# Output phase, second block: the high-part split of the last four w_out row blocks moves from GpSimd to ScalarE

A Trainium2 kernel in raw Bass, reviewed for correctness before it was run.

## The reference

~~~python
import jax, jax.numpy as jnp
from jax import lax
import numpy as np
D_MODEL = 1024
BATCH = 1
SEQ = 2048
DEPTH = 1
D_MIX = D_MODEL
D_RG = D_MIX // 2
D_ML = D_MIX - D_RG
RG_BLOCKS = 8
RG_BLOCK_DIM = D_RG // RG_BLOCKS
RG_C = 8.0
ML_HEADS = 4
ML_HEAD_DIM = D_ML // ML_HEADS
ML_CHUNK = 64
CONV_WIDTH = 4
D_FF = 4 * D_MODEL
EPS = 1e-6
SPLIT_SIZES = (D_RG, D_RG, D_ML, D_ML, D_ML, D_ML, ML_HEADS, ML_HEADS)
D_IN = sum(SPLIT_SIZES)
kernel_name = "hymba_rglru_mlstm_sandwich_layer"
def rmsnorm(x, g):
    xf = x.astype(jnp.float32)
    y = xf * lax.rsqrt(jnp.mean(xf * xf, axis=-1, keepdims=True) + EPS) * g.astype(jnp.float32)
    return y.astype(x.dtype)
def causal_depthwise_conv(x, w, b):
    c = x.shape[-1]
    y = lax.conv_general_dilated(
        x, w[:, None, :].astype(x.dtype), window_strides=(1,),
        padding=[(CONV_WIDTH - 1, 0)], dimension_numbers=("NWC", "WIO", "NWC"),
        feature_group_count=c)
    return y + b.astype(x.dtype)
def rg_lru(x, gate_r_w, gate_r_b, gate_i_w, gate_i_b, lam):
    bsz, s, _ = x.shape
    xf = x.astype(jnp.float32)
    xb = xf.reshape(bsz, s, RG_BLOCKS, RG_BLOCK_DIM)
    r = jax.nn.sigmoid(jnp.einsum("bsgi,gij->bsgj", xb, gate_r_w.astype(jnp.float32)).reshape(bsz, s, D_RG)
                       + gate_r_b.astype(jnp.float32))
    i = jax.nn.sigmoid(jnp.einsum("bsgi,gij->bsgj", xb, gate_i_w.astype(jnp.float32)).reshape(bsz, s, D_RG)
                       + gate_i_b.astype(jnp.float32))
    log_a = -RG_C * r * jax.nn.softplus(-lam.astype(jnp.float32))
    a = jnp.exp(log_a)
    b_in = jnp.sqrt(-jnp.expm1(2.0 * log_a)) * (i * xf)
    def combine(c1, c2):
        a1, b1 = c1
        a2, b2 = c2
        return a1 * a2, a2 * b1 + b2
    _, h = lax.associative_scan(combine, (a, b_in), axis=1)
    return h
def mlstm_chunkwise(q, k, v, log_i, log_f):
    bsz, s, nh, dh = q.shape
    L = ML_CHUNK
    nc = s // L
    to_chunks = lambda t: t.reshape(bsz, nc, L, nh, dh).transpose(0, 3, 1, 2, 4)
    q = to_chunks(q) * (dh ** -0.5)
    k = to_chunks(k)
    v = to_chunks(v)
    log_i = log_i.reshape(bsz, nc, L, nh).transpose(0, 3, 1, 2)
    log_f = log_f.reshape(bsz, nc, L, nh).transpose(0, 3, 1, 2)
    bcum = jnp.cumsum(log_f, axis=-1)
    b_last = bcum[..., -1]
    w = b_last[..., None] - bcum + log_i
    m_loc = jnp.max(w, axis=-1)
    kw = jnp.exp(w - m_loc[..., None])
    c_loc = jnp.einsum("bhcl,bhcld,bhcle->bhcde", kw, k, v)
    n_loc = jnp.einsum("bhcl,bhcld->bhcd", kw, k)
    def step(carry, inp):
        c_st, n_st, m_st = carry
        c_l, n_l, m_l, bl = inp
        m_new = jnp.maximum(bl + m_st, m_l)
        s_old = jnp.exp(bl + m_st - m_new)
        s_new = jnp.exp(m_l - m_new)
        c_new = s_old[..., None, None] * c_st + s_new[..., None, None] * c_l
        n_new = s_old[..., None] * n_st + s_new[..., None] * n_l
        return (c_new, n_new, m_new), (c_st, n_st, m_st)
    init = (jnp.zeros((bsz, nh, dh, dh), jnp.float32),
            jnp.zeros((bsz, nh, dh), jnp.float32),
            jnp.zeros((bsz, nh), jnp.float32))
    xs = (c_loc.transpose(2, 0, 1, 3, 4), n_loc.transpose(2, 0, 1, 3),
          m_loc.transpose(2, 0, 1), b_last.transpose(2, 0, 1))
    _, (c_prev, n_prev, m_prev) = lax.scan(step, init, xs)
    c_prev = c_prev.transpose(1, 2, 0, 3, 4)
    n_prev = n_prev.transpose(1, 2, 0, 3)
    m_prev = m_prev.transpose(1, 2, 0)
    d_mat = bcum[..., :, None] - bcum[..., None, :] + log_i[..., None, :]
    causal = jnp.tril(jnp.ones((L, L), dtype=bool))
    d_mat = jnp.where(causal, d_mat, -jnp.inf)
    inter_log = bcum + m_prev[..., None]
    m_s = jnp.maximum(inter_log, jnp.max(d_mat, axis=-1))
    p = jnp.exp(d_mat - m_s[..., None])
    scores = jnp.einsum("bhcsd,bhcjd->bhcsj", q, k) * p
    inter_w = jnp.exp(inter_log - m_s)
    num = (jnp.einsum("bhcsj,bhcje->bhcse", scores, v)
           + inter_w[..., None] * jnp.einsum("bhcsd,bhcde->bhcse", q, c_prev))
    den = jnp.sum(scores, axis=-1) + inter_w * jnp.einsum("bhcsd,bhcd->bhcs", q, n_prev)
    h = num / jnp.maximum(jnp.abs(den), jnp.exp(-m_s))[..., None]
    return h.transpose(0, 2, 3, 1, 4).reshape(bsz, s, nh, dh)
def hybrid_mixer(u, w_in, rg_conv_w, rg_conv_b, rg_gate_r_w, rg_gate_r_b, rg_gate_i_w, rg_gate_i_b,
                 rg_lambda, ml_conv_w, ml_conv_b, ml_igate_b, ml_fgate_b, rg_out_gain, ml_out_gain, w_out):
    bsz, s, _ = u.shape
    proj = jnp.einsum("bsd,de->bse", u, w_in.astype(u.dtype))
    idx = np.cumsum(SPLIT_SIZES)[:-1].tolist()
    rg_x, rg_gate, ml_q, ml_k, ml_v, ml_o, ml_i, ml_f = jnp.split(proj, idx, axis=-1)
    rg_xc = causal_depthwise_conv(rg_x, rg_conv_w, rg_conv_b)
    h_rg = rg_lru(rg_xc, rg_gate_r_w, rg_gate_r_b, rg_gate_i_w, rg_gate_i_b, rg_lambda)
    y_rg = rmsnorm(h_rg * jax.nn.gelu(rg_gate.astype(jnp.float32)), rg_out_gain)
    qk = jax.nn.silu(causal_depthwise_conv(jnp.concatenate([ml_q, ml_k], axis=-1), ml_conv_w, ml_conv_b))
    q, k = jnp.split(qk.astype(jnp.float32), 2, axis=-1)
    hd = (bsz, s, ML_HEADS, ML_HEAD_DIM)
    log_i = ml_i.astype(jnp.float32) + ml_igate_b.astype(jnp.float32)
    log_f = jax.nn.log_sigmoid(ml_f.astype(jnp.float32) + ml_fgate_b.astype(jnp.float32))
    h_ml = mlstm_chunkwise(q.reshape(hd), k.reshape(hd), ml_v.astype(jnp.float32).reshape(hd), log_i, log_f)
    h_ml = jax.nn.sigmoid(ml_o.astype(jnp.float32)).reshape(hd) * h_ml
    y_ml = rmsnorm(h_ml, ml_out_gain.reshape(ML_HEADS, ML_HEAD_DIM)).reshape(bsz, s, D_ML)
    y = jnp.concatenate([y_rg, y_ml], axis=-1).astype(u.dtype)
    return jnp.einsum("bse,ed->bsd", y, w_out.astype(u.dtype))
def setup_inputs(seed: int = 0) -> dict:
    key = jax.random.key(seed)
    ks = jax.random.split(key, 24)
    f32 = jnp.float32
    nrm = lambda k, shape, scale: jax.random.normal(k, shape, f32) * scale
    gain = lambda k, shape: 1.0 + 0.02 * jax.random.normal(k, shape, f32)
    u = jax.random.uniform(ks[9], (DEPTH, D_RG), f32, 0.9, 0.999)
    p = u ** (1.0 / RG_C)
    rg_lambda = jnp.log(p) - jnp.log1p(-p)
    ml_fgate_b = jnp.linspace(3.0, 6.0, ML_HEADS, dtype=f32)[None, :] + nrm(ks[13], (DEPTH, ML_HEADS), 0.1)
    return {
        "x": jax.random.normal(ks[0], (BATCH, SEQ, D_MODEL), f32),
        "pre_mix_gain": gain(ks[1], (DEPTH, D_MODEL)),
        "w_in": nrm(ks[2], (DEPTH, D_MODEL, D_IN), D_MODEL ** -0.5),
        "rg_conv_w": nrm(ks[3], (DEPTH, CONV_WIDTH, D_RG), CONV_WIDTH ** -0.5),
        "rg_conv_b": nrm(ks[4], (DEPTH, D_RG), 0.02),
        "rg_gate_r_w": nrm(ks[5], (DEPTH, RG_BLOCKS, RG_BLOCK_DIM, RG_BLOCK_DIM), RG_BLOCK_DIM ** -0.5),
        "rg_gate_r_b": nrm(ks[6], (DEPTH, D_RG), 0.02),
        "rg_gate_i_w": nrm(ks[7], (DEPTH, RG_BLOCKS, RG_BLOCK_DIM, RG_BLOCK_DIM), RG_BLOCK_DIM ** -0.5),
        "rg_gate_i_b": nrm(ks[8], (DEPTH, D_RG), 0.02),
        "rg_lambda": rg_lambda,
        "ml_conv_w": nrm(ks[10], (DEPTH, CONV_WIDTH, 2 * D_ML), CONV_WIDTH ** -0.5),
        "ml_conv_b": nrm(ks[11], (DEPTH, 2 * D_ML), 0.02),
        "ml_igate_b": nrm(ks[12], (DEPTH, ML_HEADS), 0.1),
        "ml_fgate_b": ml_fgate_b,
        "rg_out_gain": gain(ks[14], (DEPTH, D_RG)),
        "ml_out_gain": gain(ks[15], (DEPTH, D_ML)),
        "w_out": nrm(ks[16], (DEPTH, D_MIX, D_MODEL), D_MIX ** -0.5),
        "post_mix_gain": gain(ks[17], (DEPTH, D_MODEL)),
        "pre_mlp_gain": gain(ks[18], (DEPTH, D_MODEL)),
        "mlp_w_up": nrm(ks[19], (DEPTH, D_MODEL, D_FF), D_MODEL ** -0.5),
        "mlp_w_down": nrm(ks[20], (DEPTH, D_FF, D_MODEL), D_FF ** -0.5),
        "post_mlp_gain": gain(ks[21], (DEPTH, D_MODEL)),
    }
def reference(x, pre_mix_gain, w_in, rg_conv_w, rg_conv_b, rg_gate_r_w, rg_gate_r_b, rg_gate_i_w,
              rg_gate_i_b, rg_lambda, ml_conv_w, ml_conv_b, ml_igate_b, ml_fgate_b, rg_out_gain,
              ml_out_gain, w_out, post_mix_gain, pre_mlp_gain, mlp_w_up, mlp_w_down, post_mlp_gain):
    h = x
    for l in range(DEPTH):
        u = rmsnorm(h, pre_mix_gain[l])
        mix = hybrid_mixer(u, w_in[l], rg_conv_w[l], rg_conv_b[l], rg_gate_r_w[l], rg_gate_r_b[l],
                           rg_gate_i_w[l], rg_gate_i_b[l], rg_lambda[l], ml_conv_w[l], ml_conv_b[l],
                           ml_igate_b[l], ml_fgate_b[l], rg_out_gain[l], ml_out_gain[l], w_out[l])
        h = h + rmsnorm(mix, post_mix_gain[l])
        v = rmsnorm(h, pre_mlp_gain[l])
        ff = jnp.square(jax.nn.relu(jnp.einsum("bsd,df->bsf", v, mlp_w_up[l].astype(v.dtype))))
        ff = jnp.einsum("bsf,fd->bsd", ff, mlp_w_down[l].astype(v.dtype))
        h = h + rmsnorm(ff, post_mlp_gain[l])
    return h
_drawn_inputs = setup_inputs
def setup_inputs(seed=0):
    import zlib
    import numpy as np
    out = dict(_drawn_inputs(seed))
    spreads = {}
    factors = {'rg_gate_r_b': 8.0,
     'rg_gate_i_b': 8.0,
     'ml_conv_b': 6.159,
     'ml_igate_b': 200.0,
     'rg_out_gain': 94.843,
     'ml_out_gain': 83.651,
     'post_mix_gain': 10.297,
     'pre_mlp_gain': 41.835,
     'post_mlp_gain': 55.589}
    for name, (base, spread) in spreads.items():
        noise = np.random.default_rng([zlib.crc32(name.encode()), seed]).standard_normal(out[name].shape)
        drawn = base * np.exp(spread * noise) if base else spread * noise
        out[name] = __import__('jax').numpy.asarray(drawn.astype(out[name].dtype))
    for name, factor in factors.items():
        out[name] = (out[name] * factor).astype(out[name].dtype)
    return out
~~~

## The kernel before

This version passed the check below.

Parts that the change does not touch are left out, as marked.

~~~python
import math
from contextlib import ExitStack
import concourse.bass as bass
from concourse import mybir
F32 = mybir.dt.float32
F32R = mybir.dt.float32r
ALU = mybir.AluOpType
ACT = mybir.ActivationFunctionType
ds = bass.ds
P = 128
D = 1024
SEQ = 2048
KT = D // P
NG = 4
CHUNK = 128
TILE = 512
NT = SEQ // TILE
CPT = TILE // CHUNK
NC = SEQ // CHUNK
STEPS = NG * NT
DFF = 4096
EPS = 1e-6
HD = 128
BIG = 1.0e30
SQRT_2_PI = math.sqrt(2.0 / math.pi)
LOG_SQRT_EPS = 0.5 * math.log(EPS)
EXP_CAP = 43.0
UNITS = ("q", "k", "v", "x", "o", "g")
W_COL = {"x": 0, "g": 512, "q": 1024, "k": 1536, "v": 2048, "o": 2560, "if": 3072}
K_ML_CONV, K_RG_CONV, K_QB, K_KB, K_XB, K_RB, K_IB, K_LAM, K_RG_GAIN, K_ML_GAIN, K_PRE_MLP = (
    0, 8, 12, 13, 14, 15, 16, 17, 18, 19, 20)
PAR_ROWS = 88
LOG1P_TERMS = 8
class Sems:
    def __init__(self, nc, k, prefix, names, credit):
        self.credit = credit
        self.by_name = {n: new_semaphore(nc, k, prefix + n) for n in names}
    def __getitem__(self, name):
        return self.by_name[name]
    def give_credit(self, engine, names):
        for n in names.split():
            engine.sem_inc(self.by_name[n], self.credit)
    def ready(self, step):
        return step + 1 + self.credit
    def freed(self, step):
        return step + 1
def fold_log1p(nc, dve, sem, count, z, s, t, out):
    def link(ins):
# ... lines 49 to 61 left out
    link(nc.vector.tensor_scalar(out, out, 2.0, None, ALU.mult))
    return count
def build_prepare(nc, a, k):
    with ExitStack() as ctx:
        def sb(name, shape, dt=F32):
            return ctx.enter_context(nc.sbuf_tensor("p_" + name, shape, dt))
        def sem(name):
            return new_semaphore(nc, k, "p_" + name)
        TG = 4
        NGR = NC // TG
# ... lines 72 to 94 left out
        R = NG * NC
# ... lines 96 to 109 left out
        tr_ps = [ctx.enter_context(nc.psum_tensor(f"p_tr_ps{b}", [P, KT, P], F32)) for b in range(2)]
        u0_in, u0_split = sem("u0_in"), sem("u0_split")
        gate_ps = [ctx.enter_context(nc.psum_tensor(f"p_gate_ps{b}", [P, 512], F32)) for b in range(2)]
        small_ps = [ctx.enter_context(nc.psum_tensor(f"p_small_ps{b}", [P, 512], F32)) for b in range(2)]
# ... lines 114 to 117 left out
        u_out = [sem(f"u_out{b}") for b in range(TG)]
        raw_in, w_split = k["raw_in_p"], sem("w_split")
        par_in, gain_in, wif_in, bias_in = sem("par_in"), sem("gain_in"), sem("wif_in"), sem("bias_in")
        const_made = sem("const_made")
# ... lines 122 to 154 left out
        def _(pool):
# ... lines 156 to 170 left out
            for r, name in enumerate(("rg_gate_r_w", "rg_gate_i_w")):
                w = a[name].rearrange("l (g h) i j -> l h i g j", h=2)
                for h in range(2):
                    pool.dma_start(k["gate_w"][64 * h:64 * h + 64, :, r, 64 * h:64 * h + 64],
                                   w[0, h]).then_inc(k["gate_w_in"], 16)
            one_bc = k["one"][:].unsqueeze(2).broadcast_to([P, KT, P])
            w_view = a["w_in"][0].rearrange("(k p) n -> p k n", p=P)
            def load_raw(c):
                col = W_COL[UNITS[c]]
                pool.dma_start(k["w_raw"][c % 3][:], w_view[:, :, col:col + P]).then_inc(raw_in[c % 3], 16)
            for c in range(3):
                load_raw(c)
            for c in range(len(UNITS)):
                pool.wait_ge(raw_in[c % 3], 16 * (c // 3 + 1))
                pool.tensor_tensor(k["w_hi"][c][:], k["w_raw"][c % 3][:], one_bc, ALU.mult).then_inc(w_split, 1)
                pool.wait_ge(w_split, 2 * c + 1)
                pool.tensor_tensor(k["w_lo"][c][:], k["w_raw"][c % 3][:], k["w_hi"][c][:].bitcast(F32), ALU.subtract
                                   ).then_inc(w_split, 1)
                pool.wait_ge(w_split, 2 * c + 2)
                if c < 3:
                    load_raw(c + 3)
# ... lines 192 to 194 left out
        def _(act):
# ... lines 196 to 224 left out
            def evacuate(j):
                for b in range(TG):
# ... lines 227 to 229 left out
                    act.wait_ge(s2["gate_mm"], i + 1)
                    nc.scalar.activation(u_f[b][:, 0:4, :], tr_ps[b % 2][:, 0:4, :], ACT.Copy
                                         ).then_inc(s2["ev_a"], 1)
            squares(0)
# ... lines 234 to 241 left out
            act.wait_ge(u0_in, 16)
            nc.scalar.activation(k["u_hi"][:, 0], k["u_lo"][:, 0].bitcast(F32), ACT.Copy).then_inc(u0_split, 1)
        @block.tensor
        def _(pe):
# ... lines 246 to 395 left out
def build_mixers(nc, a, k):
    with ExitStack() as ctx:
        def sb(name, shape, dt=F32):
            return ctx.enter_context(nc.sbuf_tensor("m_" + name, shape, dt))
        def sem(name):
            return new_semaphore(nc, k, "m_" + name)
        u_hi, u_lo, w_raw = k["u_hi"], k["u_lo"], k["w_raw"]
        w_hi = dict(zip(UNITS, k["w_hi"]))
        w_lo = dict(zip(UNITS, k["w_lo"]))
        gate_w = sb("gate_w", [P, 2, P])
# ... lines 406 to 436 left out
        unit_ps = [ctx.enter_context(nc.psum_tensor(f"m_unit_ps{b}", [P, TILE], F32)) for b in range(3)]
        bank3, bank4, s_ps, n_ps, d_ps = (ctx.enter_context(nc.psum_tensor("m_" + n, [P, 512], F32))
                                          for n in ("bank3", "bank4", "s_ps", "n_ps", "d_ps"))
        unit_bank = {u: unit_ps[i % 3] for i, u in enumerate(UNITS)}
        PE_S = "mm_q mm_k mm_v mm_x mm_o mm_g gate_mm tr_k tr_v s_mm st_mm num_mm ss_mm ms_mm"
        ACT_S = ("xq xk xv xx xo xg so sq sk r ii ktok vtok g2 gt av th a2 iw s_old kw e pm sb ysq on2 den2 rms yrg_hi yml_hi")
        DVE_S = ("front hist cq ck cx q_silu k_silu ix t1 bin hc h gu0 gu gg yrg0 yrg ss parg0 parg kw_arg qiw vkw kwb sp "
                 "c0 on dmax tot rec yml yrg_lo yml_lo")
        POOL_S = "ulo"
        s = Sems(nc, k, "m_", (PE_S + " " + ACT_S + " " + DVE_S + " " + POOL_S).split(), 1)
        conv_step, c_step = sem("conv_step"), sem("c_step")
        u_in, u_taken = sem("u_in"), sem("u_taken")
        raw_in = k["raw_in_m"]
        rows_in, yrg_out, yml_out = sem("rows_in"), sem("yrg_out"), sem("yml_out")
        w_split = {u: sem("w_split_" + u) for u in UNITS}
        gate_w_in = sem("gate_w_in")
        def par(kind, g):
            return k["par"][:, ds(g + kind * NG, 1)]
        block = ctx.enter_context(nc.Block())
        @block.sync
# ... lines 457 to 489 left out
        def _(pool):
            w_view = a["w_in"][0].rearrange("(k p) n -> p k n", p=P)
            def load_raw(c, g):
                pool.dma_start(w_raw[c % 3][:], w_view[:, :, ds(g * P + W_COL[UNITS[c]], P)]).then_inc(raw_in[c % 3], 16)
            def load_w_out(c):
                pool.dma_start(w_raw[c % 3][:].rearrange("p k f -> p (k f)"), a["w_out"][0, c * P:(c + 1) * P, :]
                               ).then_inc(raw_in[c % 3], 16)
            one_bc = k["one"][:].unsqueeze(2).broadcast_to([P, KT, P])
            def split(g, c, u):
                pool.wait_ge(raw_in[c % 3], g * 32 + (16 * (c // 3 + 1) - 32))
                pool.wait_ge(s["mm_" + u], g * NT + 1)
                pool.tensor_tensor(w_hi[u][:], w_raw[c % 3][:], one_bc, ALU.mult).then_inc(w_split[u], 1)
                pool.wait_ge(w_split[u], g * 2 + 1)
                pool.tensor_tensor(w_lo[u][:], w_raw[c % 3][:], w_hi[u][:].bitcast(F32), ALU.subtract
                                   ).then_inc(w_split[u], 1)
                pool.wait_ge(w_split[u], g * 2 + 2)
            def u_low(p, b):
                pool.wait_ge(u_taken, p + 1)
                pool.tensor_tensor(u_lo[:, b], u_lo[:, b].bitcast(F32), u_hi[:, b].bitcast(F32), ALU.subtract
                                   ).then_inc(s["ulo"], 1)
            for u in UNITS:
                pool.sem_inc(w_split[u], 2)
            pool.sem_inc(s["ulo"], 2)
            for c in range(3):
# ... lines 514 to 535 left out
        def _(pe):
            s.give_credit(pe, PE_S)
            def unit(u, p, b):
                pe.wait_ge(s["ulo"], s.ready(p))
                pe.wait_ge(w_split[u], (p // NT) * 2 + 2)
                if u in "qkv":
                    pe.wait_ge(s[{"q": "xx", "k": "xo", "v": "xg"}[u]], s.freed(p))
                else:
                    pe.wait_ge(s[{"x": "xq", "o": "xk", "g": "xv"}[u]], s.ready(p))
                for c in range(KT):
                    for z, (w, x) in enumerate(((w_hi, u_hi), (w_hi, u_lo), (w_lo, u_hi))):
                        last = nc.tensor.matmul(unit_bank[u][:], w[u][:, c, :], x[:, b, c, :],
                                                start=(c == 0 and z == 0), stop=(c == KT - 1 and z == 2))
                last.then_inc(s["mm_" + u], 1)
            def gates_and_transposes(m):
# ... lines 551 to 621 left out
        def _(act):
            s.give_credit(act, ACT_S)
            act.sem_inc(u_taken, 1)
            def u_high(p):
                act.wait_ge(u_in, p * 16)
                act.wait_ge(s["mm_g"], p)
                nc.scalar.activation(u_hi[:, ds(p % 2, 1)], u_lo[:, ds(p % 2, 1)].bitcast(F32), ACT.Copy
                                     ).then_inc(u_taken, 1)
            def ready(names, step):
# ... lines 631 to 635 left out
            def copy_unit(u, p):
# ... lines 637 to 640 left out
                else:
                    freed({"v": "tr_v", "o": "on", "g": "gg"}[u], p)
                    dst = {"v": v_t, "o": o_t, "g": g_x}[u][:]
                nc.scalar.activation(dst, unit_bank[u][:], ACT.Copy).then_inc(s["x" + u], 1)
            def sigmoids_1(m):
                ready("cq", m)
# ... lines 647 to 656 left out
            def sigmoids_2(m, g):
# ... lines 658 to 665 left out
                freed("vkw num_mm", m)
                nc.scalar.activation(v_tok[:].rearrange("p c e -> p (c e)"), bank4[:], ACT.Copy).then_inc(s["vtok"], 1)
                ready("tr_k", m)
                freed("st_mm", m)
                nc.scalar.activation(k_tok[:].rearrange("p c e -> p (c e)"), bank3[:], ACT.Copy).then_inc(s["ktok"], 1)
            def exponentials(m, g):
                ready("kw_arg", m)
# ... lines 673 to 705 left out
            def high_parts(m):
                ready("yrg", m)
                act.wait_ge(yrg_out, m * 32 + 32)
                nc.scalar.activation(yrg_hi[:], g_y[:], ACT.Copy).then_inc(s["yrg_hi"], 1)
                ready("yml", m)
                act.wait_ge(yml_out, m * 32 + 32)
                nc.scalar.activation(yml_hi[:], y_t[:], ACT.Copy).then_inc(s["yml_hi"], 1)
            def period(p, g_m, project, mix, following=True):
                m = p - 1
# ... lines 715 to 923 left out
def build_output(nc, a, k, out):
    NB = 2
    TB = NC // NB
    FC = 4
    NF = DFF // (FC * P)
    HALVES = 2
    SLOTS = 8
    with ExitStack() as ctx:
        def sb(name, shape, dt=F32):
            return ctx.enter_context(nc.sbuf_tensor("o_" + name, shape, dt))
        def sem(name):
            return new_semaphore(nc, k, "o_" + name)
        v_hi = sb("v_hi", [P, KT, TB * P], F32R)
        v_lo = sb("v_lo", [P, KT, TB * P], F32R)
        y_hi, y_lo = ([v[:, :, (TB - 2 + b) * P:(TB - 1 + b) * P] for b in range(2)] for v in (v_hi, v_lo))
        acc = sb("acc", [P, TB, D])
        w_hi = [t[:].rearrange("p k f -> p (k f)") for t in k["w_hi"]] + [sb(f"w_hi{i}", [P, D], F32R)[:] for i in (6, 7)]
        w_lo = [t[:].rearrange("p k f -> p (k f)") for t in k["w_lo"]] + [sb(f"w_lo{i}", [P, D], F32R)[:] for i in (6, 7)]
        w_raw = [sb(f"w_raw{i}", [P, D]) for i in range(2)]
        last_gain, last_junk = w_raw[0][:], w_raw[1][:]
        ROUNDS = NB * (NF + 1)
        stat = {n: sb(n, [P, NC]) for n in ("s_rg", "t_rg", "ss1", "ms1", "std1", "rs1", "ss2", "ms2", "std2", "rs2",
                                            "ssf", "msf", "stdf", "rsf")}
        shared = ctx.enter_context(ExitStack())
        def tile_sb(name, shape, dt=F32):
            return shared.enter_context(nc.sbuf_tensor("o_" + name, shape, dt))
        h1_t, v_t = tile_sb("h1_t", [P, D]), tile_sb("v_t", [P, D])
        post_mix, post_mlp = tile_sb("post_mix", [P, D]), tile_sb("post_mlp", [P, D])
        xh = tile_sb("xh", [P, D])
        shared.close()
        relu = [sb(f"relu{i}", [P, TILE]) for i in range(2)]
        ff_hi = sb("ff_hi", [P, FC, TB * P], F32R)
        ff_lo = sb("ff_lo", [P, FC, TB * P], F32R)
        ps = ctx.enter_context(nc.psum_tensor("o_ps", [P, 8, 512], F32))
        rg_ps, ml_ps, tr_ps, junk_ps = ps[:, 0:2], ps[:, 2:4], ps[:, 4:6], ps[:, 6:8]
        s = Sems(nc, k, "o_", ("mm_rg mix_rg mix sq1 ms1 std1 rs1 h1m h1 sq2 ms2 std2 rs2 v tr vhi vlo "
                                 "sqf msf stdf rsf fm fo").split(), 1)
        s_y = Sems(nc, k, "o_", ["mm_ml"], 2)
        s_up = Sems(nc, k, "o_", ["up_mm", "relu"], 4)
        s_ff = Sems(nc, k, "o_", ["ffsq", "ffhi", "fflo"], 2)
        s_dn = Sems(nc, k, "o_", ["dn_mm", "add"], 4)
        s_slot = Sems(nc, k, "o_", [f"up_used{i}" for i in range(FC)], 1)
        w_split = [sem(f"w_split{i}") for i in range(SLOTS)]
        raw_in = k["raw_in_o"]
        y_in = [sem(f"y_in{b}") for b in range(2)]
        last_in = sem("last_in")
        xh_in, gains_in, h1_out, fin_out, rg_scale = (
            sem("xh_in"), sem("gains_in"), sem("h1_out"), sem("fin_out"), sem("rg_scale"))
        gained = sem("gained")
        h1_tiles = k["h1_d"].rearrange("(n p) d -> p n d", p=P)
        out_tiles = out[0].rearrange("(n p) d -> p n d", p=P)
        block = ctx.enter_context(nc.Block())
        def xh_loads(B, i, what):
            if B == 0:
                return i + 1
            return TB + 2 * i + (1 if what == "h1" else 2)
        @block.sync
        def _(sp):
            def load_y(B, i, b):
                T = i + B * TB
                sp.wait_ge(s_y["mm_ml"], s_y.freed(T))
                for dst, src in ((y_hi, "yhi_d"), (y_lo, "ylo_d")):
                    sp.dma_start(dst[b].bitcast(F32), k[src][:, :, ds(T * P, P)]
                                 ).then_inc(y_in[b], 16)
            def load_gains():
                for t, name in ((post_mix, "post_mix_gain"), (post_mlp, "post_mlp_gain")):
                    sp.dma_start(t[:], a[name][0].partition_broadcast(P)).then_inc(gains_in, 16)
            def store_final(T, i):
                sp.wait_ge(s["fo"], s.ready(T))
                sp.dma_start(out_tiles[:, ds(T, 1), :], acc[:, ds(i, 1), :]).then_inc(fin_out, 16)
            def load_x(B, i):
                T = i + B * TB
                sp.wait_ge(s["h1"], s.freed(T))
                if B:
                    sp.dma_start(xh[:], h1_tiles[:, ds(T - TB, 1), :]).then_inc(xh_in, 16)
                    store_final(T - TB, i)
                sp.dma_start(xh[:], k["x_tiles"][:, ds(T, 1), :]).then_inc(xh_in, 16)
            for B in range(NB):
                if B:
                    sp.wait_ge(s_slot[f"up_used{FC - 1}"], s_slot.ready(B * NF - 1))
                load_y(B, 0, 0)
                load_y(B, 1, 1)
                if B:
                    sp.wait_ge(s_dn["dn_mm"], s_dn.ready(B * NF * 2 * TB - 1))
                load_gains()
                load_x(B, 0)
                with sp.Fori(0, TB // 2 - 1) as j:
                    load_y(B, j * 2 + 2, 0)
                    load_x(B, j * 2 + 1)
                    load_y(B, j * 2 + 3, 1)
                    load_x(B, j * 2 + 2)
                load_x(B, TB - 1)
            sp.wait_ge(s_slot[f"up_used{FC - 1}"], s_slot.ready(NB * NF - 1))
            sp.wait_ge(w_split[SLOTS - 2], ROUNDS * 2)
            sp.dma_start(last_gain, a["post_mlp_gain"][0].partition_broadcast(P)).then_inc(last_in, 16)
            sp.dma_start(v_hi[:].bitcast(F32), h1_tiles[:, (NB - 1) * TB:NC, :]).then_inc(last_in, 16)
            with sp.Fori(0, TB) as i:
                store_final(i + (NB - 1) * TB, i)
            sp.wait_ge(fin_out, 16 * NC)
        @block.gpsimd
        def _(pool):
            up = a["mlp_w_up"][0].rearrange("(k p) f -> p k f", p=P)
            down = a["mlp_w_down"][0]
            w_out = a["w_out"][0]
            def source(rnd, f, i):
                if rnd == "out":
                    return w_out[i * P:(i + 1) * P, :]
                if i < FC:
                    return up[:, :, ds(f * (FC * P) + i * P, P)]
                return down[ds(f * (FC * P) + (i - FC) * P, P), :]
            def load_raw(rnd, f, i):
                dst = w_raw[i % 2][:]
                if rnd != "out" and i < FC:
                    dst = dst.rearrange("p (k f) -> p k f", k=KT)
                pool.dma_start(dst, source(rnd, f, i)).then_inc(raw_in[i % 2], 16)
            def split_round(B, rnd, f):
                r = f + (B * (NF + 1) + (rnd != "out"))
                first = 6 if rnd == "out" and B == 0 else 0
                load_raw(rnd, f, first)
                load_raw(rnd, f, first + 1)
                for i in range(first, SLOTS):
                    pool.wait_ge(raw_in[i % 2], r * 64 + ((i // 2 + 1) * 16 - 48))
                    if rnd != "out" and i < FC:
                        raw3 = w_raw[i % 2][:].rearrange("p (k f) -> p k f", k=KT)
                        pool.tensor_tensor(raw3, raw3, k["pre_mlp"][:].unsqueeze(2).broadcast_to([P, KT, P]), ALU.mult
                                           ).then_inc(gained, 1)
                    if rnd == "out":
                        if B and i < FC:
                            pool.wait_ge(s_slot[f"up_used{i}"], s_slot.ready(B * NF - 1))
                        elif B:
                            pool.wait_ge(s_dn["dn_mm"], s_dn.ready(B * NF * 2 * TB - 1))
                    else:
                        if i < FC:
                            pool.wait_ge(s["mm_rg"], s.ready(B * TB + TB - 1))
                            pool.wait_ge(s_slot[f"up_used{i}"], f + (B * NF + 1))
                        else:
                            pool.wait_ge(s_y["mm_ml"], s_y.ready(B * TB + TB - 1))
                            pool.wait_ge(s_dn["dn_mm"], (f + B * NF) * (2 * TB) + s_dn.credit)
                    if rnd != "out" and i < FC:
                        pool.wait_ge(gained, (f + B * NF) * FC + (i + 1))
                    pool.tensor_tensor(w_hi[i], w_raw[i % 2][:], one_bc, ALU.mult).then_inc(w_split[i], 1)
                    pool.wait_ge(w_split[i], r * 2 + 1)
                    pool.tensor_tensor(w_lo[i], w_raw[i % 2][:], w_hi[i].bitcast(F32), ALU.subtract
                                       ).then_inc(w_split[i], 1)
                    if i + 2 < SLOTS:
                        pool.wait_ge(w_split[i], r * 2 + 2)
                        load_raw(rnd, f, i + 2)
                for i in (SLOTS - 2, SLOTS - 1):
                    pool.wait_ge(w_split[i], r * 2 + 2)
            one_bc = k["one"][:].broadcast_to([P, D])
            for i in range(6):
                pool.sem_inc(w_split[i], 2)
            for B in range(NB):
                split_round(B, "out", 0)
                with pool.Fori(0, NF) as f:
                    split_round(B, "mlp", f)
        @block.tensor
        def _(pe):
            s.give_credit(pe, "mm_rg tr")
            s_y.give_credit(pe, "mm_ml")
            s_up.give_credit(pe, "up_mm")
            s_dn.give_credit(pe, "dn_mm")
            for i in range(FC):
                pe.sem_inc(s_slot[f"up_used{i}"], 1)
            def product(dst, groups, then=None):
                n = len(groups)
                for i, (sh, sl, mh, ml) in enumerate(groups):
                    nc.tensor.matmul(dst, sh, mh, start=(i == 0), stop=False)
                    nc.tensor.matmul(dst, sh, ml, start=False, stop=False)
                    last = nc.tensor.matmul(dst, sl, mh, start=False, stop=(i == n - 1))
                return last
            def project(B, i, b):
                T = i + B * TB
                r = B * (NF + 1)
                pe.wait_ge(y_in[b], (T // 2 + 1) * 32)
                for part, (bank, evac) in enumerate(((rg_ps, "mix_rg"), (ml_ps, "mix"))):
                    ks = range(part * 4, part * 4 + 4)
                    for c in ks:
                        pe.wait_ge(w_split[c], r * 2 + 2)
                    pe.wait_ge(s[evac], s.freed(T))
                    for h in range(HALVES):
                        cols = slice(h * 512, (h + 1) * 512)
                        last = product(bank[:, h, :], [(y_hi[b][:, c, :], y_lo[b][:, c, :], w_hi[c][:, cols],
                                                        w_lo[c][:, cols]) for c in ks])
                    last.then_inc(s["mm_rg"] if part == 0 else s_y["mm_ml"], 1)
            def transposes(T):
                pe.wait_ge(s["v"], s.ready(T))
                pe.wait_ge(s["vlo"], s.freed(T))
                for c in range(KT):
                    last = nc.tensor.transpose(tr_ps[:, c // 4, (c % 4) * P:(c % 4 + 1) * P],
                                               v_t[:, c * P:(c + 1) * P], k["ident"][:])
                last.then_inc(s["tr"], 1)
            def chunk(B, f, between=None):
                c8 = f + B * NF
                rnd = f + (B * (NF + 1) + 1)
                for h in range(HALVES):
                    if h and between:
                        between()
                    pe.wait_ge(s["vlo"], s.ready(B * TB + (3, 7)[h]))
                    for i in range(FC):
                        n = FC * h + i
                        pe.wait_ge(w_split[i], rnd * 2 + 2)
                        pe.wait_ge(s_up["relu"], s_up.freed(c8 * 8 + n))
                        cols = slice(h * 512, (h + 1) * 512)
                        last = product(ps[:, n % 4, :], [
                            (w_hi[i][:, c * P:(c + 1) * P], w_lo[i][:, c * P:(c + 1) * P], v_hi[:, c, cols],
                             v_lo[:, c, cols]) for c in range(KT)])
                        if h == 0:
                            last.then_inc(s_up["up_mm"], 1)
                        else:
                            last.then_inc(s_slot[f"up_used{i}"], 1)
                for i in range(FC):
                    pe.wait_ge(w_split[FC + i], rnd * 2 + 2)
                for t in range(TB):
                    if t % 4 == 0:
                        pe.wait_ge(s_ff["fflo"], s_ff.ready(c8 * 8 + (t + 3)))
                    for h in range(HALVES):
# ... lines 1141 to 1144 left out
                        product(ps[:, 4 + n % 4, :], [
                            (ff_hi[:, i, toks], ff_lo[:, i, toks], w_hi[FC + i][:, cols], w_lo[FC + i][:, cols])
                            for i in range(FC)]).then_inc(s_dn["dn_mm"], 1)
            for B in range(NB):
                T0 = B * TB
                if B:
                    pe.wait_ge(s_dn["add"], s_dn.ready(B * NF * 16 - 1))
                project(B, 0, 0)
                with pe.Fori(0, TB // 2 - 1) as j:
# ... lines 1154 to 1163 left out
                chunk(B, 0, last_transposes)
                with pe.Fori(1, NF) as f:
                    chunk(B, f)
        @block.scalar
        def _(act):
# ... lines 1169 to 1173 left out
                    act.wait_ge(s[n], s.ready(step))
            def square_sum(src, n, T, junk=junk_ps.rearrange("p h d -> p (h d)")):
                act.wait_ge(s["sq1"], s.freed(T))
                nc.scalar.activation(junk, src, ACT.Square,
                                     accum_out=stat["ss" + n][:, ds(T, 1)]).then_inc(s["sq" + n], 1)
            def root(n, T):
                ready("ms" + n, T)
                nc.scalar.activation(stat["std" + n][:, ds(T, 1)], stat["ms" + n][:, ds(T, 1)], ACT.Sqrt
                                     ).then_inc(s["std" + n], 1)
            def final_square(B, i):
                T = i + B * TB
                square_sum(acc[:, ds(i, 1), :], "f", T)
                root("f", T)
            def tile_steps(B, i, b):
                T = i + B * TB
                if B:
                    final_square(B - 1, i)
                ready("mm_rg", T)
                act.wait_ge(s["v"], s.freed(T))
                act.wait_ge(h1_out, T * 16 + 16)
                nc.scalar.activation(h1_t[:], rg_ps.rearrange("p h d -> p (h d)"), ACT.Copy,
                                     scale=stat["s_rg"][:, ds(T, 1)]).then_inc(s["mix_rg"], 1)
                ready("mix", T)
                square_sum(h1_t[:], "1", T)
                root("1", T)
                ready("h1", T)
                act.dma_start(h1_tiles[:, ds(T, 1), :], h1_t[:]).then_inc(h1_out, 16)
                square_sum(h1_t[:], "2", T)
                root("2", T)
            def tile_evac(B, i):
                T = i + B * TB
                ready("tr", T)
                nc.scalar.activation(v_hi[:, :, ds(i * P, P)], tr_ps.rearrange("p a (b t) -> p (a b) t", t=P), ACT.Copy
                                     ).then_inc(s["vhi"], 1)
            def chunk(B, f):
                for n in range(8):
                    U = (f + B * NF) * 8 + n
                    if n < FC:
                        act.wait_ge(s_up["up_mm"], (f + B * NF) * 4 + (n + 1 + s_up.credit))
                    else:
                        act.wait_ge(s_slot[f"up_used{n - FC}"], f + (B * NF + 2))
                    act.wait_ge(s_ff["fflo"], s_ff.freed(U))
                    nc.scalar.activation(relu[n % 2][:], ps[:, n % 4, :], ACT.Relu).then_inc(s_up["relu"], 1)
                    act.wait_ge(s_ff["ffsq"], s_ff.ready(U))
                    act.wait_ge(s_dn["dn_mm"], (f + B * NF) * (2 * TB) + s_dn.credit)
                    nc.scalar.activation(ff_hi[:, n % FC, n // FC * 512:(n // FC + 1) * 512], relu[n % 2][:], ACT.Copy
                                         ).then_inc(s_ff["ffhi"], 1)
            act.wait_ge(rg_scale, 1)
            nc.scalar.activation(stat["s_rg"][:], stat["t_rg"][:], ACT.Sqrt).then_inc(rg_scale, 1)
            act.wait_ge(rg_scale, 3)
            for B in range(NB):
                if B:
                    act.wait_ge(s_dn["add"], s_dn.ready(B * NF * 16 - 1))
                tile_steps(B, 0, 0)
                with act.Fori(0, TB // 2 - 1) as j:
                    for b in (1, 0):
                        i = j * 2 + (1 if b else 2)
                        tile_evac(B, i - 1)
                        tile_steps(B, i, b)
                tile_evac(B, TB - 2)
                tile_steps(B, TB - 1, 1)
                tile_evac(B, TB - 1)
                act.wait_ge(h1_out, (B + 1) * TB * 16 + 16)
                with act.Fori(0, NF) as f:
                    chunk(B, f)
            act.wait_ge(w_split[SLOTS - 1], ROUNDS * 2)
            with act.Fori(0, TB) as i:
                T = i + (NB - 1) * TB
                act.wait_ge(s_dn["add"], i * 2 + s_dn.ready((NB * NF - 1) * 16 + 1))
                square_sum(acc[:, ds(i, 1), :].rearrange("p a d -> p (a d)"), "f", T, last_junk)
                root("f", T)
            act.wait_ge(h1_out, NC * 16 + 16)
        @block.vector
        def _(dve):
            s.give_credit(dve, "mix ms1 rs1 h1m h1 ms2 rs2 v vlo msf rsf fm fo")
            s_ff.give_credit(dve, "ffsq fflo")
            s_dn.give_credit(dve, "add")
            def ready(names, step):
                for n in names.split():
                    dve.wait_ge(s[n], s.ready(step))
            def mean(n, T):
                ready("sq" + n, T)
                nc.vector.tensor_scalar(stat["ms" + n][:, ds(T, 1)], stat["ss" + n][:, ds(T, 1)], 1.0 / D, EPS,
                                        ALU.mult, ALU.add).then_inc(s["ms" + n], 1)
            def inverse(n, T):
                ready("std" + n, T)
                nc.vector.reciprocal(stat["rs" + n][:, ds(T, 1)], stat["std" + n][:, ds(T, 1)]
                                     ).then_inc(s["rs" + n], 1)
            def final(B, i):
                T = i + B * TB
                mean("f", T)
                inverse("f", T)
                ready("rsf", T)
                if B < NB - 1:
                    dve.wait_ge(gains_in, 32 * (B + 2))
                    dve.wait_ge(xh_in, 16 * xh_loads(1, i, "h1"))
                    gain, h1 = post_mlp[:], xh[:]
                else:
                    dve.wait_ge(last_in, 32)
                    gain, h1 = last_gain, v_hi[:, i, :].bitcast(F32)
                tile = acc[:, ds(i, 1), :].rearrange("p a d -> p (a d)")
                nc.vector.scalar_tensor_tensor(out=tile, in0=tile, scalar=stat["rsf"][:, ds(T, 1)], in1=gain,
                                               op0=ALU.mult, op1=ALU.mult).then_inc(s["fm"], 1)
                ready("fm", T)
                nc.vector.tensor_tensor(tile, tile, h1, ALU.add).then_inc(s["fo"], 1)
            def tile_steps(B, i, b):
                T = i + B * TB
# ... lines 1281 to 1301 left out
            def tile_evac(B, i):
                T = i + B * TB
# ... lines 1304 to 1307 left out
            def chunk(B, f, first, last=False):
                for n in range(8):
                    U = (f + B * NF) * 8 + n
# ... lines 1311 to 1313 left out
                    dve.wait_ge(s_ff["ffhi"], s_ff.ready(U))
                    i, cols = n % FC, slice(n // FC * 512, (n // FC + 1) * 512)
                    nc.vector.tensor_tensor(ff_lo[:, i, cols], relu[n % 2][:], ff_hi[:, i, cols].bitcast(F32),
                                            ALU.subtract).then_inc(s_ff["fflo"], 1)
                for n in range(16):
                    G = (f + B * NF) * 16 + n
# ... lines 1320 to 1323 left out
                    else:
                        dve.wait_ge(s_dn["add"], G + (1 + s_dn.credit - 16))
                        nc.vector.tensor_tensor(dst, ps[:, 4 + n % 4, :], dst, ALU.add).then_inc(s_dn["add"], 1)
                    if last and n % 2 and n > 1:
                        final(B, n // 2 - 1)
                if last:
# ... lines 1330 to 1335 left out
            for B in range(NB):
# ... lines 1337 to 1347 left out
                chunk(B, 0, True)
                with dve.Fori(1, NF if B < NB - 1 else NF - 1) as f:
                    chunk(B, f, False)
            chunk(NB - 1, NF - 1, False, last=True)
def clear_semaphores(nc, k):
    handles = k.pop("handles")
# ... lines 1354 to 1374 left out
def new_semaphore(nc, k, name):
    handle = k["sems"].enter_context(nc.semaphore(name))
    k.setdefault("handles", []).append(handle)
    return handle
def hybrid_layer(nc, a, out):
    with ExitStack() as ctx:
        def sb(name, shape, dt=F32):
            return ctx.enter_context(nc.sbuf_tensor(name, shape, dt))
        k = {"ident": sb("ident", [P, P]), "rg_ss": sb("rg_ss", [P, NC]),
             "pre_mlp": sb("pre_mlp", [P, KT]), "one": sb("one", [P, 1])}
        k["w_hi"] = [sb(f"w_hi{i}", [P, KT, P], F32R) for i in range(6)]
        k["w_lo"] = [sb(f"w_lo{i}", [P, KT, P], F32R) for i in range(6)]
        for name, n in (("raw_in_p", 3), ("raw_in_m", 3), ("raw_in_o", 2)):
            k[name] = [ctx.enter_context(nc.semaphore(f"{name}{i}")) for i in range(n)]
        mixer_consts = ctx.enter_context(ExitStack())
        def sb(name, shape, dt=F32):
            return mixer_consts.enter_context(nc.sbuf_tensor(name, shape, dt))
        k |= {
# ... lines 1393 to 1402 left out
            "u_lo": sb("u_lo", [P, 2, KT, TILE], F32R),
            "w_raw": [sb(f"w_raw{i}", [P, KT, P]) for i in range(3)],
            "gate_w_in": ctx.enter_context(nc.semaphore("gate_w_in")),
        }
        k["u_d"] = nc.dram_tensor("u_d", [P, KT, SEQ], F32).ap()
        k["rows_d"] = nc.dram_tensor("rows_d", [3, NG * SEQ], F32).ap()
        k["yhi_d"] = nc.dram_tensor("yhi_d", [P, KT, SEQ], F32).ap()
        k["ylo_d"] = nc.dram_tensor("ylo_d", [P, KT, SEQ], F32).ap()
        k["h1_d"] = nc.dram_tensor("h1_d", [SEQ, D], F32).ap()
# ... lines 1412 to 1426 left out
_INS = ["x", "pre_mix_gain", "w_in", "rg_conv_w", "rg_conv_b", "rg_gate_r_w", "rg_gate_r_b", "rg_gate_i_w",
        "rg_gate_i_b", "rg_lambda", "ml_conv_w", "ml_conv_b", "ml_igate_b", "ml_fgate_b", "rg_out_gain",
        "ml_out_gain", "w_out", "post_mix_gain", "pre_mlp_gain", "mlp_w_up", "mlp_w_down", "post_mlp_gain"]
_OUT = (1, SEQ, D)
def kernel(**inputs):
# ... lines 1432 to 1436 left out
    a = {n: nc.dram_tensor("in_" + n, arrays["in_" + n].shape, F32, kind="ExternalInput").ap() for n in _INS}
    out = nc.dram_tensor("out_0", _OUT, F32, kind="ExternalOutput").ap()
    hybrid_layer(nc, a, out)
    return run_bass_kernel_spmd(nc, [arrays], core_ids=[0]).results[0]["out_0"]
~~~

## The change

The projection at the start of the second token block needs `w_out` split again into float32r high and low parts. GpSimd did both halves of each split. The high parts of slots 4 to 7 now come from a ScalarE Copy, placed where ScalarE has finished the first block, while GpSimd keeps the low parts and the loads. The wait value for the raw-weight semaphore moves into a helper, `raw_count`, so that both engines compute the same number.

~~~diff
--- before.py
+++ after.py
@@ -976,8 +976,10 @@
         def xh_loads(B, i, what):
             if B == 0:
                 return i + 1
             return TB + 2 * i + (1 if what == "h1" else 2)
+        def raw_count(r, i):
+            return r * 64 + ((i // 2 + 1) * 16 - 48)
         @block.sync
         def _(sp):
             def load_y(B, i, b):
                 T = i + B * TB
@@ -1041,9 +1043,9 @@
                 first = 6 if rnd == "out" and B == 0 else 0
                 load_raw(rnd, f, first)
                 load_raw(rnd, f, first + 1)
                 for i in range(first, SLOTS):
-                    pool.wait_ge(raw_in[i % 2], r * 64 + ((i // 2 + 1) * 16 - 48))
+                    pool.wait_ge(raw_in[i % 2], raw_count(r, i))
                     if rnd != "out" and i < FC:
                         raw3 = w_raw[i % 2][:].rearrange("p (k f) -> p k f", k=KT)
                         pool.tensor_tensor(raw3, raw3, k["pre_mlp"][:].unsqueeze(2).broadcast_to([P, KT, P]), ALU.mult
                                            ).then_inc(gained, 1)
@@ -1060,9 +1062,10 @@
                             pool.wait_ge(s_y["mm_ml"], s_y.ready(B * TB + TB - 1))
                             pool.wait_ge(s_dn["dn_mm"], (f + B * NF) * (2 * TB) + s_dn.credit)
                     if rnd != "out" and i < FC:
                         pool.wait_ge(gained, (f + B * NF) * FC + (i + 1))
-                    pool.tensor_tensor(w_hi[i], w_raw[i % 2][:], one_bc, ALU.mult).then_inc(w_split[i], 1)
+                    if not (rnd == "out" and B and i >= FC):
+                        pool.tensor_tensor(w_hi[i], w_raw[i % 2][:], one_bc, ALU.mult).then_inc(w_split[i], 1)
                     pool.wait_ge(w_split[i], r * 2 + 1)
                     pool.tensor_tensor(w_lo[i], w_raw[i % 2][:], w_hi[i].bitcast(F32), ALU.subtract
                                        ).then_inc(w_split[i], 1)
                     if i + 2 < SLOTS:
@@ -1223,8 +1226,11 @@
             act.wait_ge(rg_scale, 3)
             for B in range(NB):
                 if B:
                     act.wait_ge(s_dn["add"], s_dn.ready(B * NF * 16 - 1))
+                    for i in range(FC, SLOTS):
+                        act.wait_ge(raw_in[i % 2], raw_count(B * (NF + 1), i))
+                        nc.scalar.activation(w_hi[i], w_raw[i % 2][:], ACT.Copy).then_inc(w_split[i], 1)
                 tile_steps(B, 0, 0)
                 with act.Fori(0, TB // 2 - 1) as j:
                     for b in (1, 0):
                         i = j * 2 + (1 if b else 2)
~~~

## The check

The check is the build for the chip, then a run in the instruction-level simulator with its race detector on. The run must end, and the outputs must be finite and agree with the reference within bounds. The ways it can end:

A. it passes
B. a data race: two accesses to the same memory (SBUF, PSUM or DRAM) that nothing orders, a PSUM bank conflict among them
C. a semaphore race: a wait that different increments can meet, or an increment or clear that is not ordered with a wait and can change what the wait sees
D. deadlock or hang: instructions wait on each other for ever, whether the build finds the cycle, the simulator stops, or the run times out
E. NaN or inf turns up in an output or on the way
F. wrong values: finite, but they differ from the reference by more than the check allows
G. a read of memory that was never written or still holds another tile's data, or an access out of bounds
H. the build refuses the kernel: no space, an operand or instruction that the hardware rules do not allow, or a check of the builder such as low-precision accumulation
I. the chip stops the program with an error

## The review, before the run

With the constants of the file, `NF` = 4096/512 = 8, `FC` = 4, `SLOTS` = 8, `TB` = 8. The changed round is B = 1, "out", so r = 9. Nothing changes in B = 0 or in any "mlp" round.

**Counts on `raw_in`.** Round 0 loads only slots 6 and 7, so each semaphore ends it at 16. Rounds 1 to 8 add 64 each, giving 528. In round 9, slots 0/1 bring 544, slots 2/3 bring 560, slots 4/5 bring 576 and slots 6/7 bring 592. `raw_count(9, 4)` = 576 + 48 - 48 = 576 and `raw_count(9, 6)` = 592. ScalarE therefore waits for exactly the load it reads. The helper has the same formula as the replaced expression, so the register-valued waits inside `Fori` are unchanged.

**Counts on `w_split[4..7]`.** Slots 4 and 5 start with 2 from `pool.sem_inc`, and slots 6 and 7 get 2 in round 0. After round 8 all stand at 18. ScalarE takes each to 19, which meets `pool.wait_ge(w_split[i], r * 2 + 1)`. The subtraction takes it to 20, which is what `project` waits for. One increment was removed and one added, so the closing waits for `ROUNDS * 2` = 36 still come out.

**Two engines incrementing one semaphore.** ScalarE's increment follows a raw load that GpSimd issued after its own wait for 18 in round 8. For slots 4 and 5 that is the wait before `load_raw(rnd, f, i + 2)`; for 6 and 7 it is the closing loop. GpSimd's increment to 20 follows its wait for 19. PE's older wait for 18 precedes ScalarE through `dn_mm` and then `add`. `rg_scale`, which ScalarE both increments and awaits to 3, suggests the same handover style.

**`w_hi[4..7]` overwritten.** The last readers are the down matmuls of `chunk(0, 7)`. ScalarE first passes `act.wait_ge(s_dn["add"], s_dn.ready(B * NF * 16 - 1))`, which is 127 + 1 + 4 = 132: the credit of 4 plus all 128 adds. Each add reads the PSUM result of its down product, so every matmul that read these weights has finished. GpSimd's own round-8 write and subtraction lie before the raw load.

**`w_hi` read by GpSimd and PE.** The subtraction waits for 19, so it sees ScalarE's result. PE waits for 20, which follows the subtraction and so also follows the ScalarE write.

**`w_raw` reused.** Slot 6 loads into `w_raw[0]` only after `w_split[4]` is 20, which follows ScalarE's read of slot 4. Slot 7 follows slot 5 in the same way. Round 10's loads follow the closing waits on slots 6 and 7. No further `raw_in` increment can arrive while ScalarE waits.

**Deadlock.** This is the place that deserves the least trust, because ScalarE and GpSimd now wait on each other alternately. ScalarE does 4; GpSimd finishes 4 and loads 6; ScalarE does 5; GpSimd finishes 5 and loads 7; then 6 and 7 follow. GpSimd reaches slot 4 after `up_used0..3` and `dn_mm`, which need only block 0's work. The 128 adds of block 0 need rounds 1 to 8, which GpSimd has finished by then. PE's project needs `w_split` at 20, and ScalarE asks for `mm_rg` only after its four copies. No cycle remains.

**Shapes and dtypes.** Every `w_hi[i]` is a [128, 1024] F32R view and `w_raw` is [128, 1024] F32, contiguous. ACT.Copy from F32 to F32R is already used for `v_hi` and `yrg_hi`. All operands start at partition 0 in SBUF; no PSUM is touched.

**Numerics.** The low part is computed from the high part actually stored, so a difference in rounding between engines is absorbed. The Trainium skill's ScalarE page says the engine computes internally in FP32, so Copy adds no other error.

**Scope.** `raw_in`, `w_raw`, `w_hi`, `NF`, `FC` and `SLOTS` are visible in the ScalarE function, and the loop variable `i` clashes with nothing.

Chances: A 92%, B 2%, C 2%, D 2%, E 0.3%, F 0.7%, G 0.3%, H 0.5%, I 0.2%.

Forecast: A

## The result

The version passed the check.

## Which parts matter

Each of these was run through the same check:

- the change without its part at lines 1045 to 1045 (from `pool.wait_ge(raw_in[i % 2], r * 64 + ((i // 2 + 1) * 16 - 48))`) of the kernel before: passed the check
- the change without its part at lines 1064 to 1064 (from `pool.tensor_tensor(w_hi[i], w_raw[i % 2][:], one_bc, ALU.mult).then_in`) of the kernel before: failed with a data race ("RaceCondition: Single-core race (core 0) / WRITE(w_hi4) without proper synchronization with prior op WRITE(w_hi4) which is Pool instruction #370, but this WRITE is only synchronized with Pool instructions through #365. / Prior Instruction I-3644 :  PL TensorTensor wait:S[o_dn_mm]>=132 out=[dt.float32r@w_hi4_set:[[1024, 128], [1, 1024]]] in=[dt.float32@o_w_raw0_set:[[1024, 128], [1, 1024]], dt.float32@one_set:[[1, 128], [0, 1024]]] op=AluOpType.mult  update:S[o_w_split4]++1")
- the change without its part at lines 1227 to 1227 (from `tile_steps(B, 0, 0)`) of the kernel before: deadlocked ("DeadlockException: Deadlock detected! / simulate(): machine quiescent with 10 timeline(s) still parked — deadlock: /   core 0 I-3645: parked on SemWait { wait: SyncWait { sync_type: semaphore, id: 123, ant_name: Some("o_w_split4"), wait_mode: sem_ge_imm, wait_value: Some(19), wait_reg: None }, receive_overhead_ns: 35 }")

## Why

The pass rests on four chains in round r = 9, the "out" round of B = 1 (r = B * (NF + 1) with `NF` = 8). No other round changes.

**Who writes the high parts.** For slots 4 to 7 the guard `if not (rnd == "out" and B and i >= FC):` removes GpSimd's multiply, and ScalarE's Copy supplies it. The two edits belong together. With the guard left out, both engines wrote `w_hi4`. The detector reported a WRITE unordered with a Pool TensorTensor that waits for `o_dn_mm` >= 132. That value is `s_dn.ready(127)` = 127 + 1 + 4, so this is GpSimd's slot-4 multiply in round 9.

**The handover on `w_split`.** Slots 4 to 7 stand at 18 after round 8. ScalarE's Copy makes 19 and GpSimd's subtraction makes 20. In code order GpSimd comes to `pool.wait_ge(w_split[i], r * 2 + 1)` with i = 4. The increment that should release it is on ScalarE, just before `tile_steps(B, 0, 0)`. With ScalarE's part left out that increment exists nowhere, and the run deadlocked on `o_w_split4` with wait value 19. The message names no engine, but only GpSimd's wait asks for 19; PE's waits, of the form `r * 2 + 2`, ask for even values.

**Overwriting weights still in use.** The down matmuls of block 0 read `w_hi[4..7]`. ScalarE starts only after `act.wait_ge(s_dn["add"], s_dn.ready(B * NF * 16 - 1))`, again 132: a credit of 4 plus all 128 adds. The add consumes what a down product left in PSUM, so those reads are over. DVE's wait on `dn_mm` is in lines left out. Without that wait, for slots 4 and 5 only the raw load and ScalarE's own earlier work would precede the Copy, and neither covers the down matmuls of `chunk(0, 7)`; the loads of slots 6 and 7 come after GpSimd's wait on `dn_mm` (not run).

**Reading the right raw block.** `raw_count(9, 4)` is 576 and `raw_count(9, 6)` is 592. Before round 9 `raw_in` stands at 528. Passing r = 8 would ask for 512, already met, and let ScalarE read a buffer still being loaded (not run). Passing r = 10 would ask for 640, which round 9 cannot reach (not run).

Each `raw_in` semaphore has one load in flight. Slot 6 is loaded only after `pool.wait_ge(w_split[i], r * 2 + 2)` for slot 4, which also follows ScalarE's read of slot 4. The same load chain orders GpSimd's own round-8 use of `w_hi[4]` before the Copy, because the round-9 load is issued after GpSimd's waits for 18.

**Place in ScalarE's program.** The copies come before `tile_steps(B, 0, 0)`. Inside it `ready("mix", T)` needs the second half of the projection, for which PE waits on slots 4 to 7 at 20. Copies placed after that call should therefore hang (not run); DVE's part of that chain is in lines left out.

The line that calls `raw_count` on GpSimd decides nothing. With the old expression restored the run passed, since the formula is the same.

The evidence does not settle whether the change saves time, nor which of the chains into ScalarE's Copy the detector relied on.

## On a chip

Nothing shown ran on a chip, so whether ScalarE's Copy to float32r rounds there as the simulator has it is open. The code softens this, because GpSimd subtracts the high part actually stored in `w_hi[i]`.

## The review in hindsight

The forecast of A was right. The deciding step was the count on `w_split[4..7]`: "ScalarE takes each to 19, which meets `pool.wait_ge(w_split[i], r * 2 + 1)`", with one increment removed and one added. The two failing runs show that both edits are needed, though the first was reported on the double write and not on the count. The overwrite argument through the 128 adds, giving 132, closed the other serious risk.

One step in the deadlock paragraph is true but stops short. It says that "ScalarE asks for `mm_rg` only after its four copies". But `mm_rg` comes from the first half of `project`, whose `w_split` waits are for slots 0 to 3, and those stay wholly with GpSimd. Inside `tile_steps`, the first ScalarE wait that depends on the copies is `ready("mix", T)`, through the second half of the projection. The conclusion stands, since the copies precede the whole of `tile_steps`.

The review also left unsaid that the low parts `w_lo[4..7]` are overwritten in this round. GpSimd's kept wait on `dn_mm` at 132 covers that.

## What to carry to other kernels

When one step of a chain moves to another engine, check both ends: the old writer must be gone and the new one must make the same increment. Here a leftover writer gave a race and a missing increment gave a deadlock. The new engine's write must also be ordered after the source load and after the last readers and the last writer of the destination, by its own waits or through another engine's. For the load, count the semaphore to the full multiple of 16 and allow one transfer in flight per semaphore, as the Trainium skill's DMA page advises.
